# A change to a kernel

A Trainium2 kernel in Tile. Each change is traced through the code before it is run; then its result is given, and at the end why.

## The inputs

From the reference program:

~~~python
D_MODEL = 2048
BATCH = 1
SEQ = 256
DEPTH = 1
POOL_WIDTH = D_MODEL // 4
POOL_WINDOWS = (2, 4, 8, 16)
N_POOL_GROUPS = len(POOL_WINDOWS)
POOL_GROUP = POOL_WIDTH // N_POOL_GROUPS
RWKV_WIDTH = D_MODEL - POOL_WIDTH
HEAD_SIZE = 64
N_RWKV_HEADS = RWKV_WIDTH // HEAD_SIZE
DECAY_LORA = 64
AAA_LORA = 64
GATE_LORA = 224
RWKV_IN = 3 * RWKV_WIDTH + DECAY_LORA + AAA_LORA + GATE_LORA
IN_WIDTH = POOL_WIDTH + RWKV_IN
D_FF = 5632
MACARON_WEIGHT = 0.5
N_SUBLAYERS = 3
N_MOD = 3
NORM_EPS = 1e-6
LN_X_EPS = 1e-5 * HEAD_SIZE
kernel_name = 'hybrid_pool_rwkv7_macaron_block'
_drawn_inputs = setup_inputs
def setup_inputs(seed: int = 0) -> dict:
    key = jax.random.key(seed)
    ks = jax.random.split(key, 32)
    f32 = jnp.float32
    L, D = DEPTH, D_MODEL
    def nrm(k, shape, scale):
        return jax.random.normal(k, shape, f32) * scale
    return {
        'x': nrm(ks[0], (BATCH, SEQ, D), 1.0),
        'c': nrm(ks[1], (BATCH, D), 1.0),
        'w_ada': nrm(ks[2], (L, D, N_SUBLAYERS * N_MOD * D), 0.1 * D ** -0.5),
        'b_ada': nrm(ks[3], (L, N_SUBLAYERS * N_MOD * D), 0.02),
        'norm_pre': 1.0 + nrm(ks[4], (L, N_SUBLAYERS, D), 0.05),
        'norm_post': 1.0 + nrm(ks[5], (L, N_SUBLAYERS, D), 0.05),
        'ffn1_w_gate': nrm(ks[6], (L, D, D_FF), D ** -0.5),
        'ffn1_w_up': nrm(ks[7], (L, D, D_FF), D ** -0.5),
        'ffn1_w_down': nrm(ks[8], (L, D_FF, D), D_FF ** -0.5),
        'w_in': nrm(ks[9], (L, D, IN_WIDTH), D ** -0.5),
        'mu_shift': jax.random.uniform(ks[10], (L, RWKV_IN), f32, 0.0, 1.0),
        'pool_w': nrm(ks[11], (L, N_POOL_GROUPS, POOL_GROUP, POOL_GROUP), POOL_GROUP ** -0.5),
        'pool_scale': 1.0 + nrm(ks[12], (L, POOL_WIDTH), 0.1),
        'w0': jax.random.uniform(ks[13], (L, RWKV_WIDTH), f32, -6.0, 1.0),
        'w2': nrm(ks[14], (L, DECAY_LORA, RWKV_WIDTH), 0.1 * DECAY_LORA ** -0.5),
        'a0': nrm(ks[15], (L, RWKV_WIDTH), 0.1),
        'a2': nrm(ks[16], (L, AAA_LORA, RWKV_WIDTH), 0.5 * AAA_LORA ** -0.5),
        'g2': nrm(ks[17], (L, GATE_LORA, RWKV_WIDTH), GATE_LORA ** -0.5),
        'k_k': 0.85 + nrm(ks[18], (L, RWKV_WIDTH), 0.05),
        'k_a': 1.0 + nrm(ks[19], (L, RWKV_WIDTH), 0.05),
        'r_k': nrm(ks[20], (L, N_RWKV_HEADS, HEAD_SIZE), 0.1),
        'lnx_w': 1.0 + nrm(ks[21], (L, RWKV_WIDTH), 0.05),
        'lnx_b': nrm(ks[22], (L, RWKV_WIDTH), 0.02),
        'w_out': nrm(ks[23], (L, D, D), D ** -0.5),
        'ffn2_w_gate': nrm(ks[24], (L, D, D_FF), D ** -0.5),
        'ffn2_w_up': nrm(ks[25], (L, D, D_FF), D ** -0.5),
        'ffn2_w_down': nrm(ks[26], (L, D_FF, D), D_FF ** -0.5),
    }
def setup_inputs(seed=0):
    import zlib
    import numpy as np
    out = dict(_drawn_inputs(seed))
    spreads = {}
    factors = {'w2': 8.0, 'k_k': 2.977, 'lnx_b': 5.743}
    for name, (base, spread) in spreads.items():
        noise = np.random.default_rng([zlib.crc32(name.encode()), seed]).standard_normal(out[name].shape)
        drawn = base * np.exp(spread * noise) if base else spread * noise
        out[name] = jnp.asarray(drawn.astype(out[name].dtype))
    for name, factor in factors.items():
        out[name] = (out[name] * factor).astype(out[name].dtype)
    return out
~~~

## The kernel

This version passes the check below. Parts that the changes do not touch are left out, as marked.

~~~python
from contextlib import ExitStack
import numpy as np
import concourse.bacc as bacc
import concourse.bass as bass
import concourse.tile as tile
from concourse import mybir
from concourse.bass_utils import run_bass_kernel_spmd
F32 = mybir.dt.float32
F32R = mybir.dt.float32r
AF = mybir.ActivationFunctionType
ALU = mybir.AluOpType
PSUM = bass.MemoryType.PSUM
P = 128
T = 256
D = 2048
KD = D // P
DFF = 5632
EPS = 1e-6
# ... lines 19 to 24 stand in the diff
NP = R // P
RWKV_IN = 3 * R + 64 + 64 + 224
C = 64
NC = T // C
B = 8
LEVEL0 = B.bit_length() - 1
LOG_DECAY = -float(np.exp(-0.5))
CONST_LAYOUT = (("ident", P), ("blocks", P), ("center", P), ("tri", P), ("gmask", P),
                ("lmask", 6 * C), ("eye", C), ("recip", 4 * 16),
                ("same", P), ("bmask", C // B), ("imask", B))
def constant_pack():
    p, f = np.arange(P)[:, None], np.arange(P)[None, :]
    q, j = p % C, np.arange(C)[None, :]
    same = (p // C == f // C).astype(np.float32)
    levels = []
    for i in range(6):
        s = 1 << i
        levels.append((q == j) | ((q // (2 * s) == j // (2 * s)) & (q % (2 * s) >= s) & (j % (2 * s) < s)))
    recip = np.concatenate([1.0 / np.minimum(np.arange(1, 17), w) for w in POOL_WINDOWS])
    parts = {
        "ident": p == f,
# ... lines 46 to 51 left out
        "recip": np.broadcast_to(recip, (P, 64)),
# ... lines 53 to 57 left out
class Block:
    def __init__(self, ctx, tc, I, out):
        self.ctx, self.tc, self.nc, self.I, self.out = ctx, tc, tc.nc, I, out
        pool = lambda name, bufs, **kw: ctx.enter_context(tc.tile_pool(name=name, bufs=bufs, **kw))
        self.const = pool("const", 1)
        self.big = pool("big", 1)
        self.accs = pool("accs", 2)
# ... lines 65 to 68 left out
    def tile(self, pool, shape, dt=F32, tag=None, **kw):
        return pool.tile(shape, dt, tag=tag, name=self.name(tag), **kw)
    def constants(self):
        nc, const = self.nc, self.const
# ... lines 73 to 75 left out
        at = 0
        for key, w in CONST_LAYOUT:
            setattr(self, key, ct[:, at:at + w])
            at += w
        self.ones = self.tile(const, [P, P], tag="ones")
        nc.vector.memset(self.ones, 1.0)
        self.eps = self.tile(const, [P, 1], tag="eps")
# ... lines 83 to 85 left out
    def load_columns(self, groups):
# ... lines 87 to 89 left out
        for key, ap in groups:
            n = ap.shape[0] // P
            off = 0
# ... lines 93 to 102 left out
        with self.tc.tile_pool(name="psc", bufs=2, space=PSUM) as psc, \
                self.tc.tile_pool(name="stage", bufs=2) as stage:
            for si, (items, used) in enumerate(sets):
                st = self.tile(stage, [P, P], tag="stage")
# ... lines 107 to 120 left out
                if any(it[0] in ("mu_shift", "mu_tail", "k_a") for it in items):
                    om = self.tile(self.const, [P, P], tag=f"om{si}")
                    nc.vector.tensor_scalar(om[:, :used], ct[:, :used], -1.0, 1.0, ALU.mult, ALU.add)
                    for key, ap, off, take, at in items:
                        self.col.setdefault("1-" + key, []).append((off, take, om, at))
    def column(self, key, i):
        for off, take, ct, at in self.col[key]:
            if off <= i < off + take:
                return ct[:, at + i - off:at + i - off + 1]
        raise KeyError((key, i))
    def columns(self, key, i0, n):
        for off, take, ct, at in self.col[key]:
            a, b = max(off, i0), min(off + take, i0 + n)
            if a < b:
                yield a - i0, b - a, ct[:, at + a - off:at + b - off]
    def load(self, w, kt0, nkt, c0, nc_):
        raw = self.tile(self.raws, [P, nkt, nc_], tag="raw")
        self.nc.sync.dma_start(
            raw, w[kt0 * P:(kt0 + nkt) * P, c0:c0 + nc_].rearrange("(k p) c -> p k c", p=P))
        return raw
    def split(self, raw):
        nc = self.nc
        shape = list(raw.shape)
        hi = self.tile(self.split_pool, shape, F32R, tag="hi")
        lo = self.tile(self.split_pool, shape, F32R, tag="lo")
        with self.tc.high_priority():
            nc.scalar.copy(hi, raw)
            nc.vector.tensor_tensor(lo, raw, hi.bitcast(F32), ALU.subtract)
        return hi, lo
    def mm3(self, ps, hi, lo, x, start, stop):
        nc = self.nc
        nc.tensor.matmul(ps, hi, x[:, 0, :], start=start, stop=False)
# ... lines 153 to 187 stand in the diff
        for a in after:
            self.tc.add_manual_dep(
                pre.ins, a.ins.name,
                mybir.DependencyInfo(mybir.DependencyClass.NoSync, mybir.DependencyReason.DATA),
                reason="activation table")
        self.table = pre
    def ln_exp(self, *args, **kw):
# ... lines 195 to 197 left out
            mybir.DependencyInfo(mybir.DependencyClass.NoSync, mybir.DependencyReason.DATA),
            reason="activation table")
        return a
    def rsqrt(self, out, x, tmp):
        nc = self.nc
        self.ln_exp(out, x, AF.Ln)
        self.ln_exp(out, out, AF.Exp, scale=-0.5)
# ... lines 205 to 226 stand in the diff
        for a, n, ap in self.columns("norm_pre", s * KD + 4 * q, 4):
            nc.vector.scalar_tensor_tensor(gs[:, a:a + n], self.mod[:, 3 * s + 1, 4 * q + a:4 * q + a + n], 1.0, ap,
                                           ALU.add, ALU.mult)
# ... lines 230 to 243 stand in the diff
            nc.vector.scalar_tensor_tensor(g[:, a:a + n], self.mod[:, 3 * s + 2, a:a + n], 1.0, ap,
# ... lines 245 to 273 stand in the diff
            nonlocal chunk
            chunk += 1
            if every and chunk % every == 0:
                self.ada_step(mm)
        def act(gate, up):
            nonlocal last
            s = self.tile(actp, [P, T], tag="silu", bufs=2)
            last = nc.scalar.activation(s, gate, AF.Silu)
            nc.vector.tensor_tensor(s, s, up, ALU.mult)
            a = self.tile(actp, [P, 2, T], F32R, tag="act")
            nc.scalar.copy(a[:, 0, :], s)
            nc.vector.tensor_tensor(a[:, 1, :], s, a[:, 0, :].bitcast(F32), ALU.subtract)
            acts.append(a)
        last = None
        acts = []
        pss = [[self.tile(mm, [P, 2, T], tag="mm") for _ in range(FF_OUTER // 2)] for _ in range(2)]
        pick = lambda which, f: pss[which][f // 2][:, f % 2, :]
        loads = []
        for f in range(0, FF_OUTER, 4):
# ... lines 293 to 305 stand in the diff
                    pss.append(ps)
                    for kc in range(2):
                        raw = self.load(w, 8 * kc, 8, f * P, 2 * P)
                        tick()
                        for pc in range(2):
                            hi, lo = self.split(raw[:, 4 * pc:4 * pc + 4, :])
                            for c in range(2):
                                for k in range(4):
                                    kt = 8 * kc + 4 * pc + k
                                    cs = slice(c * P, (c + 1) * P)
                                    self.mm3(ps[c], hi[:, k, cs], lo[:, k, cs], self.hT[:, kt],
# ... lines 317 to 322 stand in the diff
                    raw = self.load(wd, f0 + 4 * kc, 4, cb * 512, 512)
                    tick()
                    for pc in range(2):
                        hi, lo = self.split(raw[:, 2 * pc:2 * pc + 2, :])
                        for c in range(4):
                            for k in range(2):
                                kt = 4 * kc + 2 * pc + k
                                cs = slice(c * P, (c + 1) * P)
                                self.mm3(ps[c], hi[:, k, cs], lo[:, k, cs], acts[kt],
                                         kt == 0, kt == n - 1)
                for c in range(4):
                    y = self.yT[:, 4 * cb + c, :]
                    if gi == 0:
# ... lines 336 to 345 stand in the diff
            for tt in range(2):
                raw = self.load(self.I["x"], tt, 1, 0, D)[:, 0, :]
                for q in range(4):
                    ps = self.tile(psx, [P, 512], tag="psx")
                    for j in range(4):
                        nc.tensor.transpose(ps[:, j * P:(j + 1) * P], raw[:, (4 * q + j) * P:(4 * q + j + 1) * P],
                                            self.ident)
                    nc.vector.tensor_copy(self.xT[:, 4 * q:4 * q + 4, tt * P:(tt + 1) * P],
                                          ps.rearrange("p (j t) -> p j t", j=4))
    def store_x(self):
        nc = self.nc
        with self.tc.tile_pool(name="psx2", bufs=4, space=PSUM) as psx:
            outs = [self.tile(self.raws, [P, D], tag="raw") for _ in range(2)]
            for q in range(4):
                for tt in range(2):
                    ps = self.tile(psx, [P, 512], tag="psx")
                    for j in range(4):
                        nc.tensor.transpose(ps[:, j * P:(j + 1) * P],
                                            self.xT[:, 4 * q + j, tt * P:(tt + 1) * P], self.ident)
                    o = outs[tt][:, q * 512:(q + 1) * 512]
                    nc.scalar.copy(o, ps)
                    nc.sync.dma_start(self.out[tt * P:(tt + 1) * P, q * 512:(q + 1) * 512], o)
    def shift(self, out, ps, key, i):
        nc = self.nc
        nc.scalar.activation(out, ps, AF.Copy, scale=self.column("1-" + key, i))
        nc.vector.scalar_tensor_tensor(out[:, 1:], ps[:, :T - 1], self.column(key, i), out[:, 1:],
                                       ALU.mult, ALU.add)
    def dense(self, w, c0, n, x, cb):
        ps = self.tile(self.mm, [P, 2, T], tag="mm")
        for kc in range(2):
            raw = self.load(w, 8 * kc, 8, c0, n * P)
            self.tick()
            for pc in range(4):
                hi, lo = self.split(raw[:, 2 * pc:2 * pc + 2, :])
                for c in range(n):
                    for k in range(2):
                        kt = 8 * kc + 2 * pc + k
                        cs = slice(c * P, (c + 1) * P)
                        self.mm3(ps[:, c, :], hi[:, k, cs], lo[:, k, cs], x[:, kt], kt == 0 and c == 0,
                                 kt == KD - 1 and c == n - 1)
        for c in range(n):
# ... lines 387 to 393 stand in the diff
        pool = lambda name, bufs, **kw: ctx.enter_context(tc.tile_pool(name=name, bufs=bufs, **kw))
        self.chunks = 0
        self.mm = pool("mmx", 2, space=PSUM)
        self.pa = pool("pa", 1, space=PSUM)
# ... lines 398 to 404 stand in the diff
        xa = self.tile(self.w1, [P, T], tag="xa")
        xg = self.tile(self.w1, [P, 2, T], tag="xg")
        nc.vector.memset(xw[C:C + 1, :], 1.0)
        last = []
        def lora(i, ps):
            if i == 0:
                self.shift(xa, ps, "mu_shift", 36)
                last.append(nc.scalar.activation(xw[:C, :], xa[:C, :], AF.Tanh))
            else:
                key, j = (("mu_shift", 37), ("mu_tail", 0))[i - 1]
                t = self.tile(self.small, [P, T], tag="t1", bufs=4)
                self.shift(t, ps, key, j)
                last.append(nc.scalar.activation(xg[:, i - 1, :], t, AF.Sigmoid))
        state, rkv = {}, {}
        def take(which, j, ps):
            t = self.tile(self.w2p, [P, T], tag="rkv"[which], bufs=4)
            self.shift(t, ps, "mu_shift", which * NP + j)
            rkv[j, which] = t
        def stage(n):
            if n - 2 in state:
                self.rwkv_b(n - 2, state[n - 2])
            if n - 1 in state:
                self.rwkv_m(n - 1, state[n - 1])
# ... lines 428 to 437 stand in the diff
        self.use_ln_exp(last)
        self.xw, self.xa, self.xg = xw, xa, xg
        for i in range(2):
            for which in range(3):
                take(which, i, banks[2 + which][:, i, :])
        for g in range(NP // 2):
            lw = self.load_lora(g)
            if g:
                for which in range(3):
                    self.dense(w_in, POOL_WIDTH + which * R + g * 2 * P, 2, self.hT,
                               lambda i, ps: take(which, 2 * g + i, ps))
            for i in range(2):
                j = 2 * g + i
                stage(j)
                state[j] = self.rwkv_a(j, *(rkv[j, w] for w in range(3)), lw, i)
        stage(NP)
        stage(NP + 1)
        for h in range(2):
            self.dense(w_in, h * 2 * P, 2, self.hT, lambda i, ps: self.pool_branch(2 * h + i, ps))
        for k in range(KD):
# ... lines 458 to 466 stand in the diff
        pw = self.tile(self.w2p, [P, P], tag="pool_w", bufs=1)
        nc.sync.dma_start(pw, self.I["pool_w"][i])
        work = self.tile(self.w2p, [P, 2, NC, P], tag="G", bufs=3).rearrange("p a c t -> p (a c t)")
        u, *s = [work[:, n * (PAD + T):(n + 1) * (PAD + T)] for n in range(3)]
        for t in [u] + s:
            nc.vector.memset(t[:, :PAD], 0.0)
        nc.scalar.copy(u[:, PAD:], ps)
        cur, step = u, 1
        while step < win:
            nxt = s[0] if cur is not s[0] else s[1]
            nc.vector.tensor_tensor(nxt[:, PAD:], cur[:, PAD:], cur[:, PAD - step:PAD + T - step], ALU.add)
            cur, step = nxt, 2 * step
        pooled = s[0] if cur is not s[0] else s[1]
        head, rest = slice(PAD, PAD + 16), slice(PAD + 16, PAD + T)
        nc.vector.scalar_tensor_tensor(pooled[:, rest], cur[:, rest], 1.0 / win, u[:, rest], ALU.mult, ALU.subtract)
        nc.vector.tensor_tensor(pooled[:, head], cur[:, head], self.recip[:, i * 16:(i + 1) * 16], ALU.mult)
        nc.vector.tensor_tensor(pooled[:, head], pooled[:, head], u[:, head], ALU.subtract)
        po = self.tile(self.pa, [P, 512], tag="sa")[:, :T]
        nc.tensor.matmul(po, pw, pooled[:, PAD:], start=True, stop=True)
        nc.scalar.activation(self.yT[:, i, :], po, AF.Copy, scale=self.column("pool_scale", i))
    def load_lora(self, g):
        nc, I = self.nc, self.I
        cs = slice(g * 2 * P, (g + 1) * 2 * P)
        w2 = self.tile(self.w2p, [C + 1, 2 * P], tag="lw2")
        a2 = self.tile(self.w2p, [P, 2 * P], tag="la2")
        g2 = self.tile(self.w2p, [P, 2, 2 * P], tag="lg2")
        nc.sync.dma_start(w2[:C, :], I["w2"][:, cs])
        nc.sync.dma_start(w2[C:C + 1, :], I["w0"][cs].rearrange("(n p) -> n p", n=1))
# ... lines 495 to 497 left out
        nc.sync.dma_start(g2[32:, 1, :], I["g2"][P:, cs])
        return w2, a2, g2
    def rwkv_a(self, j, r, k, v, lw, i):
        nc = self.nc
        w2, a2, g2 = lw
        cs = slice(i * P, (i + 1) * P)
        hs = (slice(0, C), slice(C, P))
        t1 = lambda: self.tile(self.small, [P, T], tag="t1", bufs=4)
        sa = lambda: self.tile(self.pa, [P, 512], tag="sa")
        ga = lambda: self.tile(self.pa, [P, 512], tag="ga")
        ch = lambda t: t.rearrange("p (c t) -> p c t", c=NC)
        ps = sa()
        for tt in range(2):
            nc.tensor.matmul(ps[:, tt * P:(tt + 1) * P], self.xw[:, tt * P:(tt + 1) * P], w2[:, cs],
                             start=True, stop=True)
        nc.tensor.matmul(ps[:, T:], a2[C:, cs], self.xa[C:, :], start=True, stop=True)
        e = self.tile(self.w2p, [P, 2 * T], tag="sig", bufs=1)
        self.ln_exp(e[:, :T], ps[:, :T], AF.Exp, scale=-1.0)
        self.ln_exp(e[:, T:], ps[:, T:], AF.Exp, scale=-1.0, bias=self.column("-a0", j))
        self.ln_exp(e, e, AF.Ln, bias=1.0)
        self.ln_exp(e, e, AF.Exp, scale=-1.0)
        sg, a = e[:, :T], e[:, T:]
        k_k = self.column("k_k", j)
        sq = t1()
        nc.scalar.activation(sq, k, AF.Square, scale=k_k)
        ps = sa()
        L, ns = ps[:, :T], ps[:, T:]
# ... lines 525 to 534 stand in the diff
        self.rsqrt(nrm, n2, sq)
        kk = self.tile(self.w2p, [P, T], tag="kk", bufs=1)
        nc.vector.scalar_tensor_tensor(kk, k, k_k, nrm, ALU.mult, ALU.mult)
        kp = t1()
        nc.scalar.activation(kp, a, AF.Identity, bias=self.column("1-k_a", j), scale=self.column("k_a", j))
        nc.vector.tensor_tensor(kp, kp, k, ALU.mult)
        ar = self.tile(self.w2p, [P, NC, 2, C], tag="ar", bufs=3)
        nc.vector.tensor_tensor(ar[:, :, 0, :], ch(kk), W[:, :, :C], ALU.mult)
        nc.vector.tensor_tensor(ar[:, :, 1, :], ch(r), W[:, :, 1:], ALU.mult)
        nc.vector.tensor_tensor(kk, kk, a, ALU.mult)
        bk = self.tile(self.w2p, [P, NC, 2, C], tag="bk")
        for h in range(2):
            nc.vector.scalar_tensor_tensor(bk[hs[h], :, h, :], ch(kk)[hs[h]], -1.0, ch(Wi)[hs[h]],
                                           ALU.mult, ALU.mult)
            nc.vector.tensor_tensor(bk[hs[h], :, 1 - h, :], ch(kp)[hs[h]], ch(Wi)[hs[h]], ALU.mult)
        G = self.tile(self.w2p, [P, 2, NC, P], tag="G", bufs=3)
        T1 = self.tile(self.w2p, [P, NC, C], tag="T1")
        gm = self.gmask.unsqueeze(1).broadcast_to([P, NC, P])
        eye = self.eye.unsqueeze(1).broadcast_to([P, NC, C])
        for h in range(2):
            ps = ga().rearrange("p (c t) -> p c t", c=NC)
            for c in range(NC):
                nc.tensor.matmul(ps[:, c, :], bk[hs[h], c].rearrange("p a t -> p (a t)"),
                                 ar[hs[h], c].rearrange("p a t -> p (a t)"), start=True, stop=True)
            nc.vector.tensor_tensor(G[:, h], ps, gm, ALU.mult)
            nc.vector.tensor_tensor(T1[hs[h]], G[hs[h], h, :, :C], eye[hs[h]], ALU.add)
            nc.scalar.copy(G[hs[h], h, :, :C], ar[hs[h], :, 0, :])
        rk = t1()
        nc.vector.scalar_tensor_tensor(rk, r, self.column("r_k", j), kp, ALU.mult, ALU.mult)
        ps = sa()[:, :T]
        nc.tensor.matmul(ps, self.blocks, rk, start=True, stop=True)
# ... lines 566 to 568 left out
    def rwkv_m(self, j, st):
        nc = self.nc
        T1, bk, v, W = (st[n] for n in ("T1", "bk", "v", "W"))
        hs = (slice(0, C), slice(C, P))
        units = [(c, h) for c in range(NC) for h in range(2)]
        pb = lambda: self.tile(self.pa, [P, 512], tag="pb")
# ... lines 575 to 586 left out
        ps = pb()[:, :NC * B * B]
        nc.tensor.matmul(ps, self.same, dg.rearrange("p c s t -> p (c s t)"), start=True, stop=True)
        ps = ps.rearrange("p (c s t) -> p c s t", c=NC, s=B)
# ... lines 590 to 598 left out
        nc.vector.tensor_tensor(blk(ZX[:, :, 1, :]), x.unsqueeze(2).broadcast_to([P, NC, NB, B]), bm, ALU.mult)
        ps = ch(pb()[:, :T])
        for c, h in units:
            nc.tensor.matmul(ps[hs[h], c], ZX[hs[h], c, 1], self.eye[hs[h]], start=True, stop=True)
        nc.scalar.copy(ZX[:, :, 0, :], ps)
        for n in range(LEVEL0, 6):
            ps = ch(pb()[:, :T])
            for c, h in units:
                nc.tensor.matmul(ps[hs[h], c], T1[hs[h], c], ZX[hs[h], c, 0], start=True, stop=True)
            pm = self.tile(self.w2p, [P, NC, C], tag="pm")
            nc.vector.tensor_tensor(pm, ps, self.lmask[:, n * C:(n + 1) * C].unsqueeze(1).broadcast_to([P, NC, C]),
                                    ALU.mult)
            ps = zb().rearrange("p (c z t) -> p c z t", c=NC, z=2)
            nz = self.tile(self.w2p, [P, NC, 2, C], tag="ZX") if n < 5 else None
            for c, h in units:
                if n < 5:
                    nc.tensor.matmul(ps[hs[h], c, 0], ZX[hs[h], c, 1], pm[hs[h], c], start=True, stop=True)
                nc.tensor.matmul(ps[hs[h], c, 1], pm[hs[h], c], ZX[hs[h], c, 1], start=True, stop=True)
            if n < 5:
                nc.scalar.copy(nz, ps)
                ZX = nz
        X = self.tile(self.w2p, [P, NC, C], tag="X")
        nc.scalar.copy(X, ps[:, :, 1, :])
        SV = self.tile(self.w2p, [P, NC, 2, C], tag="SV")
        S0 = self.tile(self.w2p, [P, NC, 2, C], tag="S0")
        ps = ch(pb()[:, :T])
        for c, h in units:
            nc.tensor.matmul(ps[hs[1 - h], c], v[hs[h], c * C:(c + 1) * C], self.eye[hs[h]], start=True, stop=True)
# ... lines 627 to 632 stand in the diff
        bt = self.tile(self.w2p, [P, NC, P], tag="bt")
        ps = zb().rearrange("p (c t) -> p c t", c=NC)
# ... lines 635 to 641 stand in the diff
        hs = (slice(0, C), slice(C, P))
        sb = lambda n: self.tile(self.pa, [P, 512], tag="sb")[:, :n]
        t2 = lambda: self.tile(self.w2p, [P, T], tag="t2", bufs=3)
        yp = self.tile(self.pa, [P, 512], tag="y")[:, :T]
        for c in range(NC):
            ps = sb(C)
            for h in range(2):
                q = hs[1 - h] if c == 0 else slice(0, P)
                nc.tensor.matmul(ps[hs[h]], G[q, h, c, :C], S0[q, c, h, :], start=True, stop=True)
            rh = self.tile(self.w2p, [P, C], tag="rh")
            nc.scalar.copy(rh, ps)
            ps = sb(C)
            for h in range(2):
                nc.tensor.matmul(ps[hs[h]], X[hs[h], c], rh[hs[h]], start=True, stop=True)
            nc.scalar.copy(SV[hs[0], c, 0, :], ps[hs[0]])
            nc.vector.tensor_copy(SV[hs[1], c, 1, :], ps[hs[1]])
            if c < NC - 1:
                ps = sb(C)
                for h in range(2):
                    nc.tensor.matmul(ps[hs[h]], bt[:, c, hs[h]], SV[:, c, h, :], start=True, stop=True)
                for h in range(2):
                    if c == 0:
# ... lines 664 to 670 stand in the diff
                if c > 0:
                    nc.tensor.matmul(yp[hs[h], ts], S0[hs[h], c, h, :], ar[hs[h], c, 1, :], start=False, stop=True)
        y = t2()
        nc.scalar.copy(y, yp)
        yc = self.tile(self.pa, [P, 512], tag="y")[:, :T]
        nc.tensor.matmul(yc, self.center, y, start=True, stop=True)
        sq = t2()
        nc.scalar.activation(sq, yc, AF.Square)
        ps = sb(T)
        nc.tensor.matmul(ps, self.blocks, sq, start=True, stop=True)
        var, inv = t2(), t2()
        nc.scalar.activation(var, ps, AF.Identity, bias=self.ln_eps, scale=1.0 / C)
        self.rsqrt(inv, var, sq)
        nc.vector.scalar_tensor_tensor(inv, yc, self.column("lnx_w", j), inv, ALU.mult, ALU.mult)
        nc.vector.scalar_tensor_tensor(inv, inv, self.column("lnx_b", j), st["bv"], ALU.add, ALU.add)
        ps = sb(T)
        for kt in range(2):
            nc.tensor.matmul(ps, st["g2"][:, kt, st["cs"]], self.xg[:, kt, :], start=kt == 0, stop=kt == 1)
        nc.vector.tensor_tensor(self.yT[:, 4 + j, :], inv, ps, ALU.mult)
    def vectors(self):
        I = self.I
        return [("norm_pre", I["norm_pre"]), ("norm_post", I["norm_post"]), ("c", I["c"]),
                ("pool_scale", I["pool_scale"]), ("k_k", I["k_k"]),
                ("b_ada", I["b_ada"]), ("a0", I["a0"]), ("k_a", I["k_a"]), ("r_k", I["r_k"]),
                ("lnx_w", I["lnx_w"]), ("lnx_b", I["lnx_b"]), ("mu_shift", I["mu_shift"][:38 * P]),
                ("mu_tail", I["mu_shift"][RWKV_IN - P:])]
    def begin(self):
        nc = self.nc
        self.xT = self.tile(self.big, [P, KD, T], tag="xT")
        self.yT = self.tile(self.big, [P, KD, T], tag="yT")
        self.hT = self.tile(self.big, [P, KD, 2, T], F32R, tag="hT")
        self.load_columns(self.vectors())
        self.csilu = self.tile(self.const, [P, KD], tag="csilu")
        for a, n, ap in self.columns("c", 0, KD):
            self.use_ln_exp([nc.scalar.activation(self.csilu[:, a:a + n], ap, AF.Silu)])
        self.load_x()
    def phase(self, ctx, raws, split, **kw):
        tc = self.tc
        self.raws = ctx.enter_context(tc.tile_pool(name=self.name("raws"), bufs=raws))
        self.split_pool = ctx.enter_context(tc.tile_pool(name=self.name("split"), bufs=split))
        self.small = ctx.enter_context(tc.tile_pool(name=self.name("small"), bufs=2))
        self.work = lambda: self.tile(self.small, [P, 4, T], tag="work", bufs=2)
    def run(self):
# ... lines 714 to 746 stand in the diff
NAMES = ("x", "c", "w_ada", "b_ada", "norm_pre", "norm_post", "ffn1_w_gate", "ffn1_w_up", "ffn1_w_down",
         "w_in", "mu_shift", "pool_w", "pool_scale", "w0", "w2", "a0", "a2", "g2", "k_k", "k_a", "r_k",
         "lnx_w", "lnx_b", "w_out", "ffn2_w_gate", "ffn2_w_up", "ffn2_w_down")
FLAT = {"c", "b_ada", "norm_pre", "norm_post", "mu_shift", "pool_scale", "w0", "a0", "k_k", "k_a", "r_k",
        "lnx_w", "lnx_b"}
def host_layout(inputs):
    arrays = {}
# ... lines 754 to 758 left out
def kernel(**inputs):
    arrays = host_layout(inputs)
    nc = bacc.Bacc("TRN2", target_bir_lowering=False, num_devices=1)
    I = {n: nc.dram_tensor(f"in_{n}_dram", a.shape, F32, kind="ExternalInput").ap() for n, a in arrays.items()}
    out = nc.dram_tensor("out_0_dram", (T, D), F32, kind="ExternalOutput").ap()
    with tile.TileContext(nc) as tc, ExitStack() as ctx:
        Block(ctx, tc, I, out).run()
    r = run_bass_kernel_spmd(nc, [{f"in_{n}_dram": a for n, a in arrays.items()}], core_ids=[0])
    return np.asarray(r.results[0]["out_0_dram"]).reshape(1, T, D)
~~~

## The check

Each version is built for the chip and then run in the instruction-level simulator with its race detector on. The run must end, and the outputs must be finite and agree with the reference within bounds. A version can fail by a data race, a semaphore race, a deadlock, NaN or inf, wrong values, a read of memory that it has not written, or a refusal by the build. The simulator fills memory that was never written with NaN and refuses most reads of bytes that still belong to an earlier tile. Tile gives a tile its slot at its first write; tiles of one tag take their slots in the order in which the code first writes them, while other ready work may be reordered; a deadlock over slots is found when the kernel is built.

## Change 1, to the kernel above

~~~diff
--- before.py
+++ after.py
@@ -19,6 +19,7 @@
 LN_EPS = 1e-5 * 64
 FF_GROUPS = (12, 12, 12, 8)
 FF_OUTER = 6
+FF_SPILL = 4
 POOL_WIDTH = 512
 POOL_WINDOWS = (2, 4, 8, 16)
 R = 1536
@@ -153,35 +154,38 @@
         nc.tensor.matmul(ps, hi, x[:, 1, :], start=False, stop=False)
         nc.tensor.matmul(ps, lo, x[:, 0, :], start=False, stop=stop)
     def ada_begin(self, order):
-        self.ada_tasks = [(v, q, k) for q in range(4) for v in order[:2] for k in range(4)]
-        self.ada_tasks += [(v, q, k) for v in order[2:] for q in range(4) for k in range(4)]
+        self.ada_tasks = [(((order[0], q), (order[1], q)), k) for q in range(4) for k in range(4)]
+        self.ada_tasks += [(((v, 2 * h), (v, 2 * h + 1)), k) for v in order[2:] for h in range(2) for k in range(4)]
         self.ada_pos = 0
         self.mod = self.tile(self.const, [P, 9, KD], tag="mod")
     def ada_step(self, psum):
         nc = self.nc
         if self.ada_pos == len(self.ada_tasks):
             return
-        v, q, k4 = self.ada_tasks[self.ada_pos]
+        cols, k4 = self.ada_tasks[self.ada_pos]
         self.ada_pos += 1
-        raw = self.load(self.I["w_ada"], 4 * k4, 4, v * D + q * 512, 512)
+        raws = [self.load(self.I["w_ada"], 4 * k4, 4, v * D + q * 512, 512) for v, q in cols]
+        if k4 == 0:
+            self.acc = [self.tile(self.accs, [P, 512], tag="acc") for _ in cols]
         for i in range(4):
             k = 4 * k4 + i
             ck = self.csilu[:, k:k + 1]
-            if k == 0:
-                self.acc = self.tile(self.accs, [P, 512], tag="acc")
-                nc.vector.tensor_scalar(self.acc, raw[:, i, :], ck, None, ALU.mult)
-            else:
-                nc.vector.scalar_tensor_tensor(self.acc, raw[:, i, :], ck, self.acc, ALU.mult, ALU.add)
+            for raw, acc in zip(raws, self.acc):
+                if k == 0:
+                    nc.vector.tensor_scalar(acc, raw[:, i, :], ck, None, ALU.mult)
+                else:
+                    nc.vector.scalar_tensor_tensor(acc, raw[:, i, :], ck, acc, ALU.mult, ALU.add)
         if k4 == 3:
-            ps = self.tile(psum, [P, 512], tag="mm")
-            for j in range(4):
-                nc.tensor.transpose(ps[:, j * P:(j + 1) * P], self.acc[:, j * P:(j + 1) * P], self.ident)
-            m = self.mod[:, v, 4 * q:4 * q + 4]
-            nc.vector.tensor_reduce(m, ps.rearrange("p (j t) -> p j t", j=4), mybir.AxisListType.X, ALU.add)
-            for a, n_, ap in self.columns("b_ada", v * KD + 4 * q, 4):
-                nc.vector.tensor_tensor(m[:, a:a + n_], m[:, a:a + n_], ap, ALU.add)
+            for (v, q), acc in zip(cols, self.acc):
+                ps = self.tile(psum, [P, 512], tag="mm")
+                for j in range(4):
+                    nc.tensor.transpose(ps[:, j * P:(j + 1) * P], acc[:, j * P:(j + 1) * P], self.ident)
+                m = self.mod[:, v, 4 * q:4 * q + 4]
+                nc.vector.tensor_reduce(m, ps.rearrange("p (j t) -> p j t", j=4), mybir.AxisListType.X, ALU.add)
+                for a, n_, ap in self.columns("b_ada", v * KD + 4 * q, 4):
+                    nc.vector.tensor_tensor(m[:, a:a + n_], m[:, a:a + n_], ap, ALU.add)
     def ada_finish(self, upto, psum):
-        while self.ada_pos < upto * KD:
+        while self.ada_pos < upto * 8:
             self.ada_step(psum)
     def use_ln_exp(self, after):
         pre = self.nc.scalar.preload_act_table_set("natural_log_exp_and_others")
@@ -205,22 +209,26 @@
         nc.scalar.activation(tmp, out, AF.Square)
         nc.vector.scalar_tensor_tensor(tmp, x, -0.5, tmp, ALU.mult, ALU.mult)
         nc.vector.scalar_tensor_tensor(out, tmp, 1.5, out, ALU.add, ALU.mult)
-    def rstd(self, x, psum):
-        nc = self.nc
+    def sums(self, ps, block, first, last):
+        nc = self.nc
+        nc.vector.tensor_tensor(block[:, :2, :], block[:, :2, :], block[:, 2:, :], ALU.add)
+        nc.vector.tensor_tensor(block[:, 0, :], block[:, 0, :], block[:, 1, :], ALU.add)
+        nc.tensor.matmul(ps, self.ones, block[:, 0, :], start=first, stop=last)
+    def rstd(self, ss, key):
+        r = self.tile(self.small, [P, T], tag=key, bufs=1)
+        v = self.tile(self.small, [P, T], tag="t1", bufs=4)
+        self.nc.scalar.activation(v, ss, AF.Identity, bias=self.eps, scale=1.0 / D)
+        self.rsqrt(r, v, self.tile(self.small, [P, T], tag="t1", bufs=4))
+        return r
+    def pre_begin(self, psum):
         ps = self.tile(psum, [P, 512], tag="mm")[:, :T]
         for q in range(4):
             sq = self.work()
-            nc.scalar.activation(sq, x[:, 4 * q:4 * q + 4, :], AF.Square)
-            nc.vector.tensor_tensor(sq[:, :2, :], sq[:, :2, :], sq[:, 2:, :], ALU.add)
-            nc.vector.tensor_tensor(sq[:, 0, :], sq[:, 0, :], sq[:, 1, :], ALU.add)
-            nc.tensor.matmul(ps, self.ones, sq[:, 0, :], start=q == 0, stop=q == 3)
-        r = self.tile(self.small, [P, T], tag="rstd", bufs=1)
-        v = self.tile(self.small, [P, T], tag="t1", bufs=4)
-        nc.scalar.activation(v, ps, AF.Identity, bias=self.eps, scale=1.0 / D)
-        self.rsqrt(r, v, self.tile(self.small, [P, T], tag="t1", bufs=4))
-        return r
-    def pre_begin(self, psum):
-        self.pre_r = self.rstd(self.xT, psum).unsqueeze(1).broadcast_to([P, 4, T])
+            self.nc.scalar.activation(sq, self.xT[:, 4 * q:4 * q + 4, :], AF.Square)
+            self.sums(ps, sq, q == 0, q == 3)
+        self.sxx = self.tile(self.const, [P, T], tag="sxx")
+        self.nc.scalar.copy(self.sxx, ps)
+        self.pre_r = self.rstd(self.sxx, "rpre")
     def pre_block(self, s, q):
         nc = self.nc
         gs = self.tile(self.small, [P, 4], tag="gs")
@@ -230,14 +238,14 @@
         t = self.work()
         for i in range(4):
             nc.scalar.activation(t[:, i, :], self.xT[:, 4 * q + i, :], AF.Copy, scale=gs[:, i:i + 1])
-        nc.vector.tensor_tensor(t, t, self.pre_r, ALU.mult)
+        nc.vector.tensor_tensor(t, t, self.pre_r.unsqueeze(1).broadcast_to([P, 4, T]), ALU.mult)
         for i in range(4):
             k = 4 * q + i
             sh = self.mod[:, 3 * s, k:k + 1]
             nc.scalar.activation(self.hT[:, k, 0, :], t[:, i, :], AF.Identity, bias=sh)
             nc.vector.scalar_tensor_tensor(self.hT[:, k, 1, :], t[:, i, :], sh, self.hT[:, k, 0, :].bitcast(F32),
                                            ALU.add, ALU.subtract)
-    def post(self, s, weight, psum):
+    def post_begin(self, s, weight, banks):
         nc = self.nc
         g = self.tile(self.small, [P, KD], tag="gpost")
         for a, n, ap in self.columns("norm_post", s * KD, KD):
@@ -245,29 +253,74 @@
                                            ALU.add, ALU.mult)
         if weight != 1.0:
             nc.vector.tensor_scalar(g, g, weight, None, ALU.mult)
-        r = self.rstd(self.yT, psum).unsqueeze(1).broadcast_to([P, 4, T])
-        for k in range(KD):
-            nc.scalar.activation(self.yT[:, k, :], self.yT[:, k, :], AF.Copy, scale=g[:, k:k + 1])
+        self.post_g, self.post_s = g, banks
+    def post_block(self, q):
+        nc = self.nc
+        n = 1 if q == 3 else 4
+        for k in range(4 * q, 4 * q + 4, n):
+            y, x = self.yT[:, k:k + n, :], self.xT[:, k:k + n, :]
+            first, last = k == 0, k == KD - n
+            for i in range(3):
+                if i == 1:
+                    for j in range(n):
+                        nc.scalar.activation(y[:, j, :], y[:, j, :], AF.Copy, scale=self.post_g[:, k + j:k + j + 1])
+                    if len(self.post_s) == 1:
+                        break
+                w = self.work()[:, :n, :]
+                if i == 1:
+                    nc.vector.tensor_tensor(w, x, y, ALU.mult)
+                else:
+                    nc.scalar.activation(w, y, AF.Square)
+                ps = self.post_s[i]
+                if n == 4:
+                    self.sums(ps, w, first, False)
+                else:
+                    nc.tensor.matmul(ps, self.ones, w[:, 0, :], start=False, stop=last)
+    def post_end(self, more):
+        nc = self.nc
+        r = self.rstd(self.post_s[0], "rpost")
+        if more:
+            sxz, szz = self.post_s[1:]
+            t = self.tile(self.small, [P, T], tag="t1", bufs=4)
+            nc.vector.tensor_tensor(t, r, szz, ALU.mult)
+            nc.vector.scalar_tensor_tensor(t, sxz, 2.0, t, ALU.mult, ALU.add)
+            nc.vector.tensor_tensor(t, t, r, ALU.mult)
+            nc.vector.tensor_tensor(self.sxx, self.sxx, t, ALU.add)
+            self.pre_r = self.rstd(self.sxx, "rpre")
+        rb = r.unsqueeze(1).broadcast_to([P, 4, T])
         for q in range(4):
             qs = slice(4 * q, 4 * q + 4)
-            nc.vector.tensor_tensor(self.yT[:, qs, :], self.yT[:, qs, :], r, ALU.mult)
+            nc.vector.tensor_tensor(self.yT[:, qs, :], self.yT[:, qs, :], rb, ALU.mult)
             nc.vector.tensor_tensor(self.xT[:, qs, :], self.xT[:, qs, :], self.yT[:, qs, :], ALU.add)
     def outer(self, loads, block, tick, piece):
+        nc = self.nc
         for q in range(4):
             block(q)
-            for w, c0, n, outs in loads:
+            for w, c0, n, outs, parts in loads:
                 raw = self.load(w, 4 * q, 4, c0, n)
                 tick()
                 nk = min(4, piece // n)
+                if parts is not None:
+                    banks = [outs() for _ in range(n // (2 * P))]
+                    row = [(i * P, banks[i // 2][:, i % 2, :], i % 2 == 0, i % 2 == 1) for i in range(n // P)]
+                else:
+                    row = outs
                 for pc in range(0, 4, nk):
                     hi, lo = self.split(raw[:, pc:pc + nk, :])
-                    for off, ps, first, last in outs:
+                    for off, ps, first, last in row:
                         for k in range(nk):
                             kt = 4 * q + pc + k
                             cs = slice(off, off + P)
-                            self.mm3(ps, hi[:, k, cs], lo[:, k, cs], self.hT[:, kt],
-                                     first and kt == 0, last and kt == KD - 1)
-    def ffn(self, wg, wu, wd, every, mm, actp, block):
+                            start, stop = (pc + k == 0, pc + k == 3) if parts is not None else (kt == 0, kt == KD - 1)
+                            self.mm3(ps, hi[:, k, cs], lo[:, k, cs], self.hT[:, kt], first and start, last and stop)
+                if parts is not None:
+                    for i, ps in enumerate(banks):
+                        part = parts[:, 2 * i:2 * i + 2, :]
+                        if q == 0:
+                            nc.scalar.copy(part, ps)
+                        else:
+                            nc.vector.tensor_tensor(part, part, ps, ALU.add)
+    def ffn(self, wg, wu, wd, every, mm, actp, block, spill, post_begin):
         nc = self.nc
         chunk = 0
         def tick():
@@ -293,13 +346,21 @@
             for which, w in enumerate((wg, wu)):
                 n = min(4, FF_OUTER - f)
                 loads.append((w, f * P, n * P, [(i * P, pick(which, f + i), i % 2 == 0, i % 2 == 1)
-                                                for i in range(n)]))
+                                                for i in range(n)], None))
+        for f in range(0, spill, 2):
+            for which, w in enumerate((wg, wu)):
+                part = 2 * f + 2 * which
+                loads.append((w, (FF_OUTER + f) * P, 2 * P, lambda: self.tile(mm, [P, 2, T], tag="mm"),
+                              self.yT[:, part:part + 2, :]))
         self.outer(loads, block, lambda: None, 1024)
         for f in range(FF_OUTER):
             act(pick(0, f), pick(1, f))
+        for f in range(spill):
+            at = 2 * (f - f % 2) + f % 2
+            act(self.yT[:, at, :], self.yT[:, at + 2, :])
         f0 = 0
         for gi, n in enumerate(FF_GROUPS):
-            for f in range(f0 if gi else FF_OUTER, f0 + n, 2):
+            for f in range(f0 if gi else FF_OUTER + spill, f0 + n, 2):
                 pss = []
                 for w in (wg, wu):
                     ps = [self.tile(mm, [P, 2, T], tag="mm")[:, 0, :] for _ in range(2)]
@@ -317,6 +378,9 @@
                                              kt == 0, kt == KD - 1)
                 for c in range(2):
                     act(pss[0][c], pss[1][c])
+            if gi == len(FF_GROUPS) - 1:
+                self.use_ln_exp([last])
+                post_begin([self.tile(mm, [P, 512], tag="mm")[:, :T] for _ in range(3)])
             for cb in range(4):
                 ps = [self.tile(mm, [P, 2, T], tag="mm")[:, 0, :] for _ in range(4)]
                 for kc in range(n // 4):
@@ -336,10 +400,10 @@
                         nc.vector.tensor_copy(y, ps[c])
                     else:
                         nc.vector.tensor_tensor(y, y, ps[c], ALU.add)
+                if gi == len(FF_GROUPS) - 1:
+                    self.post_block(cb)
             f0 += n
             acts = []
-            if gi == len(FF_GROUPS) - 1:
-                self.use_ln_exp([last])
     def load_x(self):
         nc = self.nc
         with self.tc.tile_pool(name="psx", bufs=4, space=PSUM) as psx:
@@ -387,7 +451,7 @@
             cb(c, ps[:, c, :])
     def tick(self):
         self.chunks += 1
-        if self.chunks % 2 == 0 and self.ada_pos < 8 * KD:
+        if self.chunks % 4 == 0 and self.ada_pos < 8 * 8:
             self.ada_step(self.mm)
     def mixer(self, ctx):
         nc, tc, I = self.nc, self.tc, self.I
@@ -398,7 +462,6 @@
         self.w1 = pool("w1", 1)
         self.w2p = pool("w2p", 2)
         self.work = lambda: self.tile(self.w2p, [P, 4, T], tag="G", bufs=3)
-        self.pre_begin(self.mm)
         w_in = I["w_in"]
         lora0 = POOL_WIDTH + 3 * R
         xw = self.tile(self.w1, [C + 1, T], tag="xw")
@@ -428,10 +491,10 @@
         bank = lambda tag: self.tile(self.pa, [P, 2, T], tag=tag)
         banks = [bank(t) for t in ("sa", "ga", "pb", "zb", "sb")]
         loads = [(w_in, lora0, 352, [(0, banks[0][:, 0, :], True, False), (P, banks[0][:, 1, :], False, True),
-                                     (352 - P, banks[1][:, 0, :], True, True)])]
+                                     (352 - P, banks[1][:, 0, :], True, True)], None)]
         for which in range(3):
             loads.append((w_in, POOL_WIDTH + which * R, 2 * P,
-                          [(i * P, banks[2 + which][:, i, :], i == 0, i == 1) for i in range(2)]))
+                          [(i * P, banks[2 + which][:, i, :], i == 0, i == 1) for i in range(2)], None))
         self.outer(loads, lambda q: self.pre_block(1, q), self.tick, 512)
         for i in range(3):
             lora(i, banks[i // 2][:, i % 2, :])
@@ -458,9 +521,14 @@
             y = self.yT[:, k, :]
             nc.scalar.copy(self.hT[:, k, 0, :], y)
             nc.vector.tensor_tensor(self.hT[:, k, 1, :], y, self.hT[:, k, 0, :].bitcast(F32), ALU.subtract)
+        self.ada_finish(8, self.mm)
+        self.post_begin(1, 1.0, [bank(t)[:, 0, :] for t in ("sa", "ga", "pb")])
         for q in range(8):
             self.dense(I["w_out"], q * 2 * P, 2, self.hT,
                        lambda i, ps: nc.scalar.copy(self.yT[:, 2 * q + i, :], ps))
+            if q % 2:
+                self.post_block(q // 2)
+        self.post_end(True)
     def pool_branch(self, i, ps):
         nc, win = self.nc, POOL_WINDOWS[i]
         PAD = 16
@@ -525,10 +593,10 @@
         for tt in range(2):
             nc.tensor.matmul(L[:, tt * P:(tt + 1) * P], sg[:, tt * P:(tt + 1) * P], self.tri, start=True, stop=True)
         nc.tensor.matmul(ns, self.blocks, sq, start=True, stop=True)
-        W = self.tile(self.w2p, [P, NC, C + 1], tag="W", bufs=3)
+        W = self.tile(self.w2p, [P, NC, C + 1], tag="W")
         nc.vector.memset(W[:, :, 0:1], 1.0)
         self.ln_exp(W[:, :, 1:], ch(L), AF.Exp)
-        Wi = self.tile(self.w2p, [P, T], tag="Wi")
+        Wi = self.tile(self.w2p, [P, T], tag="Wi", bufs=1)
         self.ln_exp(Wi, L, AF.Exp, scale=-1.0)
         n2, nrm = t1(), t1()
         nc.vector.tensor_scalar(n2, ns, 1e-24, None, ALU.max)
@@ -627,6 +695,8 @@
         for h in range(2):
             nc.scalar.copy(SV[hs[1 - h], :, h, :], ps[hs[1 - h]])
             nc.scalar.copy(S0[hs[1 - h], :, h, :], ps[hs[1 - h]])
+        wc = self.tile(self.w2p, [P, NC, 1], tag="wc")
+        nc.vector.tensor_copy(wc, W[:, :, C:])
         bkw = self.tile(self.w2p, [P, NC, 2 * C], tag="bkw", bufs=1)
         nc.vector.tensor_tensor(bkw, bk.rearrange("p c a t -> p c (a t)"),
                                 W[:, :, C:].broadcast_to([P, NC, 2 * C]), ALU.mult)
@@ -635,7 +705,7 @@
         for c in range(NC):
             nc.tensor.transpose(ps[:, c, :], bkw[:, c, :], self.ident)
         nc.vector.tensor_copy(bt, ps)
-        st.update(X=X, SV=SV, S0=S0, bt=bt)
+        st.update(X=X, SV=SV, S0=S0, bt=bt, W=wc)
     def rwkv_b(self, j, st):
         nc = self.nc
         G, ar, X, SV, S0, bt, W = (st[n] for n in ("G", "ar", "X", "SV", "S0", "bt", "W"))
@@ -664,7 +734,7 @@
                         nc.scalar.copy(S0[hs[h], 1, h, :], ps[hs[h]])
                     else:
                         nc.vector.scalar_tensor_tensor(S0[hs[h], c + 1, h, :], S0[hs[h], c, h, :],
-                                                       W[hs[h], c, C:], ps[hs[h]], ALU.mult, ALU.add)
+                                                       W[hs[h], c, :], ps[hs[h]], ALU.mult, ALU.add)
             ts = slice(c * C, (c + 1) * C)
             for h in range(2):
                 nc.tensor.matmul(yp[hs[h], ts], SV[:, c, h, :], G[:, h, c, C:], start=True, stop=c == 0)
@@ -714,33 +784,29 @@
         I, tc = self.I, self.tc
         self.constants()
         with ExitStack() as ph:
-            self.phase(ph, 5, 3)
+            self.phase(ph, 5, 4)
             self.begin()
             self.ada_begin((1, 0, 2, 4, 3, 5, 7, 6, 8))
             mm = ph.enter_context(tc.tile_pool(name="mm1", bufs=8, space=PSUM))
             actp = ph.enter_context(tc.tile_pool(name="act1", bufs=15))
             self.pre_begin(mm)
             def block(q):
-                for _ in range(8):
+                for _ in range(4):
                     self.ada_step(mm)
                 self.pre_block(0, q)
-            self.ffn(I["ffn1_w_gate"], I["ffn1_w_up"], I["ffn1_w_down"], 2, mm, actp, block)
-            self.ada_finish(5, mm)
-            self.post(0, 0.5, mm)
+            self.ffn(I["ffn1_w_gate"], I["ffn1_w_up"], I["ffn1_w_down"], 4, mm, actp, block, FF_SPILL,
+                     lambda banks: (self.ada_finish(5, mm), self.post_begin(0, 0.5, banks)))
+            self.post_end(True)
         with ExitStack() as ph:
             self.phase(ph, 3, 4)
             self.mixer(ph)
-            self.ada_finish(8, self.mm)
-            self.post(1, 1.0, self.mm)
         with ExitStack() as ph:
             self.phase(ph, 5, 3)
             mm = ph.enter_context(tc.tile_pool(name="mm2", bufs=8, space=PSUM))
             actp = ph.enter_context(tc.tile_pool(name="act2", bufs=15))
-            self.pre_begin(mm)
-            self.ffn(I["ffn2_w_gate"], I["ffn2_w_up"], I["ffn2_w_down"], 6, mm, actp,
-                     lambda q: self.pre_block(2, q))
-            self.ada_finish(9, mm)
-            self.post(2, 0.5, mm)
+            self.ffn(I["ffn2_w_gate"], I["ffn2_w_up"], I["ffn2_w_down"], 12, mm, actp, lambda q: self.pre_block(2, q), 0,
+                     lambda banks: (self.ada_finish(9, mm), self.post_begin(2, 0.5, banks[:1])))
+            self.post_end(False)
         with ExitStack() as ph:
             self.phase(ph, 5, 3)
             self.store_x()
~~~

### Trace

1. The hunks, in order.
 - `FF_SPILL = 4` is new.
 - `ada_begin`, `ada_step` and `ada_finish` now handle two modulation columns per task: two `raw`, two `acc`, two `mm` banks.
 - `rstd` is split into `sums`, `rstd(ss, key)` and `pre_begin`. New tags are `rpre` and `rpost` in `self.small`, and `sxx` in `const`.
 - `pre_block` broadcasts `self.pre_r` itself.
 - `post` becomes `post_begin`, `post_block` and `post_end`, with up to three PSUM sums.
 - `outer` gains `parts`, and `ffn` spills four features into `yT`.
 - The mixer ticks every 4 chunks, drops its `pre_begin`, and uses banks `sa`, `ga`, `pb` for sums.
 - `W` goes to 2 slots, `Wi` to 1, and `wc` is added.
 - `run` sets phase 1 split to 4 and drops the third-phase `pre_begin`.

2. Does the paired task list cover the same work? The first part has 4 x 4 = 16 tasks, each for (1,q) and (0,q). Each of the seven other vectors has 2 x 4 = 8, so the total is 72 = 9*8. `ada_finish(5)` stops at 40 = 16 + 24: vectors 1, 0, 2, 4, 3. Post 0 needs 2 and the mixer needs 4 and 3. `ada_finish(8)` stops at 64, adding 5, 7, 6, and 9 adds 8. In `block(q)` four steps finish tasks 4q to 4q+3, exactly vectors 1 and 0 of block q. The counts close.

3. Can the two-tile step run out of slots? `accs` has 2 slots. The next pair waits for the transposes of the last pair, which precede it. In the mixer `raws` has 3: the dense chunk, then two ada loads. The chunk is consumed by `split` and the ada loads by VectorE, with no mutual need. This closes.

4. PSUM in ffn1's outer pass: `pss` holds 2 x 3 = 6 banks of 8. Each spill load takes one bank (n = 256, `n // (2 * P)` = 1) and each ada pair takes one at a time. At q=0 the first ada banks are reduced before `pss` is first written, so two banks rotate freely.

5. Spill indices. f=0 gives gate part 0 and up part 2; f=2 gives 4 and 6. Reading back, f=0..3 give `at` = 0, 1, 4, 5 with up 2, 3, 6, 7. These match. Weight columns start at 6 and 8, and the remaining loop runs from 10 to 12, so `acts` holds 12 in order. Piece 1024 with n=256 gives `nk` = 4. The start falls on k=0 of the even half, which clears the whole bank; the odd half then finds clear bits and overwrites, the rule that the Trainium skill's PSUM page gives for two groups with disjoint columns. q=0 copies into `yT` before any add. `yT` is not otherwise used until the down projection.

6. Sums. For q=0..2 one matmul per bank uses n=4; for q=3 four matmuls use n=1. `first` holds only at k=0, `last` at k=15. Bank 0 sums y² before scaling, bank 1 sums x·gy, bank 2 sums (gy)². The update is sxx + r(2·sxz + r·szz), the square of x + r·gy. Each VectorE operation has one PSUM input, as the PSUM page requires. In ffn1's last group the banks are 3 sums plus 4 outputs, leaving one for ada: 8. In ffn2 only `banks[:1]` is written; the other two are never read.

7. Mixer banks: `bank("sa")`, `bank("ga")` and `bank("pb")` are first written after `pool_branch` and the heads end. `dense` uses `mmx`, and ada stops at 64. No later user of those tags exists.

8. `wc` is copied from `W[:, :, C:]` before `st.update(... W=wc)`, and `rwkv_b` reads `W[hs[h], c, :]`, a `[64, 1]` scalar with the right bytes. `W` lives from `rwkv_a(j)` to `rwkv_m(j)`, called in `stage(j+1)` before the next write, so two slots suffice. `Wi` is used only inside `rwkv_a`.

9. Space in phase 1: big 64 KiB, accs 4, raws 40, split 32, small about 14, act 32, with constants of roughly 12: near 198 KiB against the 208 of the SBUF page. The mixer loses one `W` and one `Wi` (about 2 KiB) and gains `sxx`, an extra small tile and `wc`: about even.

10. Who holds the bytes of `pre_r` when they are read? `post_end(True)` sets `self.pre_r = self.rstd(self.sxx, "rpre")`, and `rstd` takes `self.tile(self.small, [P, T], tag=key, bufs=1)`. `self.small` is entered in `phase` on the context `ph`, which closes right after `self.post_end(True)`. The next reader is `self.pre_block(1, q)`, in the second `with`, after a new `raws`, `split`, `small`, `w1` and `w2p` have been opened over that space. The removed `self.pre_begin(self.mm)` used to make `pre_r` inside the phase that read it. `sxx` was moved to `const`, but `rpre` was not.

11. Which new bytes land there? If tags lie in order of creation, phase 1 has raws 40960 and split 32768, so small starts at 73728 and `rpre` follows `work` at 81920. In phase 2 raws take 24576 and split 16384, then small and `w1` end near 51 KiB. Within `w2p`, `G` takes 12 KiB and r, k, v take 12 KiB, so 81920 falls in the lora weights, loaded after the outer pass. For the last phase, `rpre` of the mixer lies between 40960 and about 47 KiB, under the third phase's `hi` tiles (raws 40960, then split). `split` writes `hi` at q=0, while `pre_block(2, 1..3)` still reads `pre_r`.

12. Could a late release save it? If each release waits for every accessor, including ones after the pool closes, `hi` would wait for `pre_block(2, 3)`, which needs no `hi`, and the order could survive. If the closing of the pool ends the tile, `pre_block` reads a tile with no memory of its own. The printed lines do not decide it.

13. Weighing. Indices, banks, sums and slots close. The one fault is the tile `rpre`, read in two later phases after its pool is closed, first at `pre_block(1, 0)`. The likeliest outcome is a refused read of bytes no longer belonging to that tile. A slot deadlock or a pass through late release remains possible.

Verdict before the run: it reads memory that it has not written, or goes out of bounds (chance of passing: 42 in 100).

### Result

The version deadlocked.

~~~text
DeadlockException: Deadlock detected!
Tile hi_1152_9411 (needed by I-9413, InstTensorCopy from kernel.py::148) is waiting for a slot of tag 'hi' of pool 'split_1130' (bufs=4); all of that tag's slots are held by hi_1143_9357, hi_1145_9370, hi_1147_9383, hi_1149_9396.
Tile raw_1162_9479 (needed by I-9480, InstDMACopy from kernel.py::139) is waiting for a slot of tag 'raw' of pool 'raws_1129' (bufs=3); all of that tag's slots are held by raw_1151_9409, raw_1156_9443, raw_1161_9477.
Tile gs_1198_9709 (needed by I-9710, InstTensorScalarPtr from kernel.py::236) is waiting for a slot of tag 'gs' of pool 'small_1131' (bufs=2); all of that tag's slots are held by gs_1140_9339, gs_1170_9525.
Tile x_1435_10953 (needed by I-10954, InstTensorCopy from kernel.py::659) is waiting for a slot of tag 'x' of pool 'w1' (bufs=1); all of that tag's slots are held by x_1290_10204.
If the tiles on a line above must be live at the same time, raise bufs= for their tag or give some of them another tag.
  line 830, in kernel: with tile.TileContext(nc) as tc, ExitStack() as ctx:
~~~

## Trying a fix

Step 10 found it: `rpre` outlives `ph`. In the second phase `pre_block(1, q)` stalls: `gs_1140_9339` and `gs_1170_9525` stay held, and four `hi` tiles likely wait for its `hT`. Likely a `G` tile over `rpre` waits for readers that need it. `rpre` needs phase-independent memory.

~~~diff
--- before.py
+++ after.py
@@ -216,5 +216,5 @@
         nc.tensor.matmul(ps, self.ones, block[:, 0, :], start=first, stop=last)
     def rstd(self, ss, key):
-        r = self.tile(self.small, [P, T], tag=key, bufs=1)
+        r = self.tile(self.const if key == "rpre" else self.small, [P, T], tag=key, bufs=1)
         v = self.tile(self.small, [P, T], tag="t1", bufs=4)
         self.nc.scalar.activation(v, ss, AF.Identity, bias=self.eps, scale=1.0 / D)
~~~

`const` stays open through all phases, so no later tile needs the bytes of `rpre`. One slot serves its three tiles, since each is written after the `pre_block` reads of the one before. The 1 KiB leaves `small` in the first two phases and is added to the third, which has the old `rstd` room. `rpost` is read only in its own phase. A second fault hidden by the deadlock, in the sums, or a fault in space, is the remaining risk. Chance of passing: 82 in 100.

The patched version passed the check.

The run confirms that moving `rpre` out of `self.small` ends the deadlock and that no second fault was behind it; the patched version was not run on a chip. It does not show which new tile waited for those bytes. The try's "old `rstd` room" is not spare in the third phase, because `rpost` takes it; that phase has room because its `split` has three slots where the first phase has four. The patch cures the fault for the check and keeps the whole change, at the price of 1 KiB held throughout. Calling `self.rstd(self.sxx, ...)` inside each reading phase is another place to mend.

## Why change 1 failed

A tile read after its pool closes holds space that its own readers' new tiles may need. The rule comes from the code and the deadlock, and the passing run agrees with it. In the mixer the reader itself allocates: `t = self.work()` draws tag `G` from the newly opened `w2p`. The old tile is released only after all four blocks have read it, while block 0 needs its work tile first. The message does not name the pair, but it shows `gs_1140_9339`, the `gs` of block 0, still held. Only the activations into `t` read that tile, and their other input `xT` is ready, so the `G` tile of block 0 had no place yet.

Before the change each `rstd` result was made and last read while one phase's `small` was open, so no release depended on a later pool.

On a chip. The build stops while the instructions are being ordered, so no program exists and nothing reaches a chip.

The trace in hindsight. Step 10 found the right tile and reader. Step 12 went wrong: it tried late release only on `hi` against `pre_block(2, 3)` in the last phase, and concluded that "the order could survive". It never tried the first phase change, where `pre_block` itself allocates through `self.work = lambda: self.tile(self.w2p, [P, 4, T], tag="G", bufs=3)`. Following that call with a release that waits for all four blocks gives a cycle to test.

Step 11 placed `rpre` under the lora weights by assuming creation order and a tile-by-tile wait; neither is printed, and the stall already at block 0 speaks against relying on it. Step 13 ranked a refused read above the deadlock with nothing to support that ranking, although a tile with a pending reader has a release that others can wait for. The second crossing, the mixer's `rpre` read by `pre_block(2, q)`, is gone from the patched version too, since the same line serves both.

To carry over. When a change carries a tile across the close of its pool, check whether a late reader, or anything that it waits for, first needs a tile from a pool opened since, because the old tile's release and the new tile's space can then wait on each other.
